# A change to a kernel

A Trainium2 kernel in raw Bass. Each change is traced through the code before it is run; then its result is given, and at the end why.

## The inputs

From the reference program:

~~~python
D_MODEL = 2048
BATCH = 1
SEQ = 256
DEPTH = 1
DN_HEADS = 16
DN_DK = 128
DN_DV = 128
DN_CONV = 4
DN_CHUNK = 64
DN_QK = DN_HEADS * DN_DK
DN_V = DN_HEADS * DN_DV
DA_HEADS = 16
DA_HEAD_DIM = 64
DA_V_DIM = 2 * DA_HEAD_DIM
DA_QK = DA_HEADS * 2 * DA_HEAD_DIM
DA_V = DA_HEADS * DA_V_DIM
Q_BLOCK = 128
D_FF = -(-8 * D_MODEL // (3 * 256)) * 256
DEEPNORM_ALPHA = (2 * DEPTH) ** 0.25
DEEPNORM_BETA = (8 * DEPTH) ** -0.25
LN_EPS = 1e-5
RMS_EPS = 1e-6
IN_SIZES = (DN_QK, DN_QK, DN_V, DN_V, DN_HEADS, DN_HEADS, DA_QK, DA_QK, DA_V, D_MODEL, D_MODEL)
D_IN = sum(IN_SIZES)
kernel_name = 'hybrid_gdn_diffattn_alibi_deepnorm'
_drawn_inputs = setup_inputs
def setup_inputs(seed: int = 0) -> dict:
    key = jax.random.key(seed)
    ks = jax.random.split(key, 16)
    f32 = jnp.float32
    bounds = _partition_bounds()
    def dense(k, shape, fan_in, gain=1.0):
        return jax.random.normal(k, shape, f32) * (gain * fan_in ** -0.5)
    col_scale = np.ones((D_IN,), np.float32)
    col_scale[bounds[2]:bounds[3]] = DEEPNORM_BETA
    col_scale[bounds[8]:bounds[9]] = DEEPNORM_BETA
    x = jax.random.normal(ks[0], (BATCH, SEQ, D_MODEL), f32)
    w_in = dense(ks[1], (DEPTH, D_MODEL, D_IN), D_MODEL) * jnp.asarray(col_scale)
    conv_w = dense(ks[2], (DEPTH, DN_CONV, 2 * DN_QK + DN_V), DN_CONV)
    a_log = jnp.log(jax.random.uniform(ks[3], (DEPTH, DN_HEADS), f32, 1.0, 16.0))
    dt = jnp.exp(jax.random.uniform(ks[4], (DEPTH, DN_HEADS), f32, math.log(1e-3), math.log(1e-1)))
    dt_bias = dt + jnp.log(-jnp.expm1(-dt))
    dn_norm_w = 1.0 + 0.02 * jax.random.normal(ks[5], (DEPTH, DN_DV), f32)
    da_lambda = 0.1 * jax.random.normal(ks[6], (DEPTH, 4, DA_HEAD_DIM), f32)
    da_norm_w = 1.0 + 0.02 * jax.random.normal(ks[7], (DEPTH, DA_V_DIM), f32)
    w_branch_a = dense(ks[8], (DEPTH, DN_V, D_MODEL), DN_V, DEEPNORM_BETA)
    w_branch_b = dense(ks[9], (DEPTH, DA_V, D_MODEL), DA_V, DEEPNORM_BETA)
    w_out = dense(ks[10], (DEPTH, D_MODEL, D_MODEL), D_MODEL, DEEPNORM_BETA)
    ln_g = 1.0 + 0.02 * jax.random.normal(ks[11], (DEPTH, 2, D_MODEL), f32)
    ln_b = 0.02 * jax.random.normal(ks[12], (DEPTH, 2, D_MODEL), f32)
    w_gate = dense(ks[13], (DEPTH, D_MODEL, D_FF), D_MODEL, DEEPNORM_BETA)
    w_up = dense(ks[14], (DEPTH, D_MODEL, D_FF), D_MODEL, DEEPNORM_BETA)
    w_down = dense(ks[15], (DEPTH, D_FF, D_MODEL), D_FF, DEEPNORM_BETA)
    return {'x': x, 'w_in': w_in, 'conv_w': conv_w, 'a_log': a_log, 'dt_bias': dt_bias,
            'dn_norm_w': dn_norm_w, 'da_lambda': da_lambda, 'da_norm_w': da_norm_w,
            'w_branch_a': w_branch_a, 'w_branch_b': w_branch_b, 'w_out': w_out,
            'ln_g': ln_g, 'ln_b': ln_b, 'w_gate': w_gate, 'w_up': w_up, 'w_down': w_down}
def setup_inputs(seed=0):
    import zlib
    import numpy as np
    out = dict(_drawn_inputs(seed))
    spreads = {}
    factors = {'a_log': 3.048, 'dn_norm_w': 8.0, 'da_lambda': 3.354, 'da_norm_w': 8.0}
    for name, (base, spread) in spreads.items():
        noise = np.random.default_rng([zlib.crc32(name.encode()), seed]).standard_normal(out[name].shape)
        drawn = base * np.exp(spread * noise) if base else spread * noise
        out[name] = __import__('jax').numpy.asarray(drawn.astype(out[name].dtype))
    for name, factor in factors.items():
        out[name] = (out[name] * factor).astype(out[name].dtype)
    return out
~~~

## The kernel

This version passes the check below. Parts that the changes do not touch are left out, as marked.

~~~python
import math
from contextlib import ExitStack
import numpy as np
import concourse.bass as bass
from concourse import mybir
F32 = mybir.dt.float32
I32 = mybir.dt.int32
F32R = mybir.dt.float32r
ALU = mybir.AluOpType
ACT = mybir.ActivationFunctionType
X = mybir.AxisListType.X
P = 128
D = 2048
SEQ = 256
TOK = SEQ // P
KC = D // P
HEADS = 16
HB = 4
NB = HEADS // HB
CH = 64
SB = 32
CONV = 4
D_FF = -(-8 * D // (3 * 256)) * 256
NG = 512
# ... lines 25 to 36 stand in the diff
O_HI, O_LO = 18, (19, 20)
MASK = (17, 18)
SCAN = 1
# ... lines 40 to 50 left out
TPG = KC // TK
# ... lines 52 to 54 left out
LAMBDA_INIT = 0.8 - 0.6 * math.exp(0.0)
# ... lines 56 to 59 left out
BODY = 4 * TPG
N_DN, N_DA = 0, NB * BODY
N_GB = N_DA + NB * BODY
N_BR = N_GB + BODY
N_OUT = N_BR + 2 * BODY
N_FFN = N_OUT + BODY
# ... lines 66 to 74 left out
PARAM = {}
_at = 0
for _n, _w in [("conv", NB * 3 * HB * CONV), ("dnw", P), ("daw", P), ("dt", HEADS), ("alog", HEADS)]:
    PARAM[_n] = (_at, _at + _w)
    _at += _w
NPARAM = _at
# ... lines 81 to 85 left out
def build(nc, xT, xrow, weights, w_ab, consts, early, params, lam_in, ln_in, out):
# ... lines 87 to 89 left out
    def sem(name):
        return ctx.enter_context(nc.semaphore(name))
    with ctx:
# ... lines 93 to 111 left out
        S = tmp("S", [P, HB, P])
        zs = tmp("zs", [P, 2, NG])
        stage = tmp("stage", [P, 4, 8, SB])
        oT = tmp("oT", [P, 4, 8, SB])
        dn.close()
        act_b = sb("act_b", [P, 2, KC, SEQ], F32R)
# ... lines 118 to 123 stand in the diff
        cst = sb("cst", [P, NCONST])
        par = sb("par", [P, NPARAM])
        scal = sb("scal", [P, NB, NSC])
# ... lines 127 to 129 left out
        sm = sb("sm", [P, 72])
# ... lines 131 to 137 left out
        hraw = sb("hraw", [P, TOK, NG])
        qT = sb("qT", [P, HB, SEQ])
        kT = sb("kT", [P, HB, SEQ])
        vda = sb("vda", [P, TOK, NG])
        soft = sb("soft", [P, 9 * P])
        pr = soft[:, 0:6 * P].rearrange("p (m n) -> p m n", m=2)
        pT = soft[:, 6 * P:9 * P]
        ln_flat = scal[:, :, :].rearrange("p j n -> p (j n)")
        ln_rows = ln_flat[0:SB, 0:P]
# ... lines 147 to 152 stand in the diff
            a, b = CONST[name]
            return cst[:, a:b]
# ... lines 155 to 157 left out
        ident = c("ident")
# ... lines 159 to 166 left out
        def bc(ap, n):
            return ap.unsqueeze(2).broadcast_to([P, ap.shape[1], n])
        def rep(ap, m):
            return ap.unsqueeze(1).broadcast_to([P, m, ap.shape[1]])
# ... lines 171 to 175 left out
        def flat(ap):
            return ap.rearrange("p a b -> p (a b)")
# ... lines 178 to 183 left out
        warm = flat(TTf[:, :, :])
        centre, sums = (flat(QKT[:, :, :])[:, i * P:(i + 1) * P] for i in range(2))
        vtok = flat(kT[:, :, :]).rearrange("p (a q x) -> p a q x", a=4, x=SB)
# ... lines 187 to 192 stand in the diff
        xf = [b[:, t, :].rearrange("p (q s) -> p q s", q=4) for b in (hraw, vda) for t in range(TOK)]
        vr8, vn8, od8 = units(vr), units(vn), units(od)
# ... lines 195 to 206 left out
        raw_full = [sem(f"raw_full{i}") for i in range(RING)]
        hi_done = sem("hi_done")
        lo_done = sem("lo_done")
        tile_used = sem("tile_used")
        evac = [sem("evac_even"), sem("evac_odd")]
        xt_full = [sem(f"xt_full{i}") for i in range(len(XP))]
        half_full = [sem(f"half_full{i}") for i in range(HALVED)]
        ab_full = sem("ab_full")
        first_hi = sem("first_hi")
        first_lo = sem("first_lo")
        zeros = sem("zeros")
        const_full = sem("const_full")
        sums_kept = sem("sums_kept")
# ... lines 220 to 225 stand in the diff
        xres_used = sem("xres_used")
        out_full = sem("out_full")
        x_hi = sem("x_hi")
        x_lo = sem("x_lo")
        once = """pe_passed pe_ab pe_abT act_ab2 dve_ab2 act_abT dve_two pe_sc0 act_pro dve_pro dve_sc0 act_tot dve_lam act_lam
            dve_lnT dve_x1 pe_x1T x1f act_x1T dve_x1T pe_y act_beta act_gc pe_gT act_gT act_var dve_var act_root act_sig act_xn pro_chain ln_chain""".split()
        counted = """pe_conv dve_raw dve_conv act_silu dve_cw act_tap
            dve_g act_past act_decay pe_ktok act_sqk dve_ktail pe_kk dve_at dve_t act_tt dve_x pe_x pe_p dve_p pe_t
# ... lines 234 to 240 stand in the diff
            def __init__(self, eng, sm_, base=0):
                self.eng, self.sem, self.base, self.n = eng, sm_, base, 0
            def mark(self, ins):
                self.n += 1
                ins.then_inc(self.sem, 1)
                return self.base + self.n
            def until(self, count):
                self.eng.wait_ge(self.sem, count)
            def __call__(self, ins):
                self.until(self.mark(ins))
        def by_block(dst):
            return dst.rearrange("p h (t a x) -> p (h t) a x", t=TOK, x=SB)
# ... lines 253 to 256 left out
        def hi(buf, k, n, t0=0, t1=SEQ):
            return buf[:, 0, bass.ds(k, n), t0:t1]
        def lo(buf, k, n, t0=0, t1=SEQ):
            return buf[:, 1, bass.ds(k, n), t0:t1]
# ... lines 261 to 282 left out
        def _(sp):
            def x_in(i):
                a, b = XP[i]
                sp.dma_start(xt(a, b), xT[a // 4, :, a % 4:a % 4 + b - a, :]).then_inc(xt_full[i], 16)
            def w_in(i):
                if i < HALVED:
                    sp.dma_start(raw[:, i, 0], weights[i][:, 0:NG]).then_inc(half_full[i], 16)
                    sp.dma_start(raw[:, i, 1], weights[i][:, NG:2 * NG]).then_inc(raw_full[i], 16)
                else:
                    sp.dma_start(raw[:, i].rearrange("p k n -> p (k n)"), weights[i]).then_inc(raw_full[i], 16)
# ... lines 293 to 296 left out
            sp.dma_start(w_first, w_ab.rearrange("p (k c) -> p k c", c=2 * HEADS)).then_inc(ab_full, 16)
            total = weights.shape[0]
            def later(m, rs=range(RING)):
                for r in rs:
                    sp.wait_ge(hi_done, RING * m + r - RING + 1)
                    sp.wait_ge(lo_done, RING * m + r - RING + 1)
# ... lines 303 to 307 left out
            sp.dma_start(cst[:, :], consts).then_inc(const_full, 16)
            sp.dma_start(par[:, :], params).then_inc(const_full, 16)
            sp.dma_start(vda[:, 0, 0:4 * CH], lam_in).then_inc(const_full, 16)
# ... lines 311 to 317 stand in the diff
            for i in range(6):
                later(out_m + i)
                if i == 1:
                    sp.wait_ge(N["dve_m"], 1 + NB)
                if 1 <= i < 5:
                    a = slice((i - 1) * NG, i * NG)
                    sp.dma_start(lnp[:, :, a], ln_in[0, :, :, a]).then_inc(ln_full, 16)
                if i in (3, 5):
                    g = (i + 1) // 2
                    sp.wait_ge(xres_used, g - 1)
                    sp.dma_start(xres[g % 2], xrow[g]).then_inc(xres_full[g % 2], 16)
# ... lines 329 to 331 left out
            sp.wait_ge(N["dve_x1"], 8)
            sp.dma_start(lnp, ln_in[1]).then_inc(ln_full, 16)
            for i in range(8):
                t, cq = divmod(i, 4)
                sp.wait_ge(N["dve_x1"], 8 + i + 1)
                sp.dma_start(out[0, t * P:(t + 1) * P, cq * NG:(cq + 1) * NG], y[:, t, cq * NG:(cq + 1) * NG]
                             ).then_inc(out_full, 16)
            sp.wait_ge(out_full, 16 * 8)
        @block.tensor
        def _(pe):
            def mm(o, l, r, start=True, stop=True):
                return nc.tensor.matmul(o, l, r, start=start, stop=stop)
# ... lines 344 to 358 left out
            def gemm_tile(n, q, a, k0, pair, last):
# ... lines 360 to 365 left out
                for k in range(TK):
                    for t in range(TOK):
                        xh = a[:, 0, k0 + k, t * P:(t + 1) * P]
                        xl = a[:, 1, k0 + k, t * P:(t + 1) * P]
                        first = k0 + k == 0
# ... lines 371 to 494 left out
            def dn_scan(j, s, alone=False):
# ... lines 496 to 538 left out
                if alone and s in OT_SLOTS:
                    t = OT_SLOTS.index(s)
                    pe.wait_ge(N["dve_oh"], 1 + 2 * j + t + 1)
                    for h in range(HB):
                        last = nc.tensor.transpose(B4[2 + t][:, h, :], od[:, t, h, :], ident)
                    last.then_inc(N["pe_oT"], 1)
# ... lines 545 to 560 stand in the diff
                            for m in range(2):
                                a = slice(m * CH, (m + 1) * CH)
# ... lines 563 to 584 stand in the diff
                for t in range(TOK):
                    for i in range(4):
                        last = nc.tensor.transpose(B4[t][:, i, :], hraw[:, t, i * P:(i + 1) * P], ident)
                last.then_inc(N["pe_mT"], 1)
            def body(n, g, a, mixes=(), before=None):
                for i in range(4):
                    pair = i % 2
                    pe.wait_ge(evac[pair], g + i // 2)
                    for q in range(TPG):
                        s = i * TPG + q
                        if before:
                            before(s)
                        gemm_tile(n + s, s, a, TK * q, pair, q == TPG - 1)
                        for mix in mixes:
                            mix(s)
# ... lines 600 to 610 left out
            def first_up(n, g):
                pe.wait_ge(evac[0], g)
# ... lines 613 to 622 left out
                            end.then_inc(tile_used, 1)
            def pair_of_groups(n, g, regs, x1=False):
                if x1:
# ... lines 626 to 634 stand in the diff
                pair_of_groups(N_BR + 2 * TPG * j, g0 + j, (act_a, act_b))
            def merged_ready(s):
# ... lines 637 to 647 left out
            for i in range(4):
                pe.wait_ge(evac[i % 2], g0 + NB + i // 2)
# ... lines 650 to 690 left out
        def _(act):
            def copy(o, i, scale=1.0):
                return nc.scalar.activation(o, i, ACT.Copy, scale=scale)
            def split(n, s):
                if isinstance(n, int) and n + s + AHEAD >= N_TILES:
                    return
                rounds, r = divmod(s + AHEAD, RING)
                act.wait_ge(raw_full[r], (16 // RING) * n + 16 * (rounds + 1))
                act.wait_ge(tile_used, n + s)
                copy(whi[:, r], raw[:, r]).then_inc(hi_done, 1)
# ... lines 701 to 769 left out
            def rows_out(pair, dst, func=ACT.Copy, scale=1.0):
                for t in range(TOK):
                    last = nc.scalar.activation(dst(t), pg[pair][t][:, :], func, scale=scale)
                last.then_inc(evac[pair], 1)
            def dn_evac(n, i, j):
# ... lines 775 to 779 left out
                elif i < 3:
# ... lines 781 to 786 left out
                    by_channel = flat(hraw[:, :, :]).rearrange("p (b h t i) -> p t h b i", b=4, h=HB, t=TOK)
# ... lines 788 to 795 left out
            def dn_conv(j, s):
                for kind, slots in enumerate(CONV_SLOTS):
                    if s in slots:
# ... lines 799 to 806 left out
                        for i in range(2):
                            h = 2 * half + i
                            last = nc.scalar.activation(cT[:, kind, h, :], conv_in(kind, h), ACT.Copy,
                                                        scale=cw[:, kind, h, CONV - 1:CONV])
# ... lines 811 to 825 left out
            def dn_build(j, s):
# ... lines 827 to 834 left out
                if s == 13:
                    act.wait_ge(N["pe_ktok"], 1 + j + 1)
                    act.wait_ge(N["dve_oh"], 1 + 2 * j)
                    for t in range(TOK):
                        for h in range(HB):
                            i = HB * t + h
                            last = nc.scalar.activation(QKT[:, i, :], B4[3 - 2 * t][:, h, :], ACT.Square,
                                                        accum_out=d_("ss")[:, i:i + 1])
# ... lines 843 to 868 left out
            def blocks_in(scratch, dst, full):
                for b in range(4):
                    act.dma_start(dst[b * SB:(b + 1) * SB], scratch[:, :, b].rearrange("a x (q i) -> x a q i", i=SB)
                                  ).then_inc(full, 16)
# ... lines 873 to 883 left out
            def dn_scan(j, s, alone=False):
# ... lines 885 to 888 left out
                if s == 1:
# ... lines 890 to 893 left out
                    copy(od[:, 0], B4[3]).then_inc(N["act_o0"], 1)
                if s == 5:
                    act.wait_ge(N["dve_o1"], 1 + j + 1)
                    nc.scalar.activation(QKT[:, :, :], od8, ACT.Square).then_inc(N["act_osq"], 1)
# ... lines 898 to 901 left out
                if alone and s - 1 in OT_SLOTS:
                    t = OT_SLOTS.index(s - 1)
                    act.wait_ge(N["pe_oT"], 1 + t + 1)
                    copy(hi(act_a, HB * j, HB, t * P, (t + 1) * P), B4[2 + t]).then_inc(N["act_oT"], 1)
            def body(n, evac_fn, mixes=()):
                for s in range(BODY):
                    split(n, s)
                    for mix in mixes:
                        mix(s)
                    if s % TPG == TPG - 1:
                        evac_fn(n + s + 1, s // TPG)
            body(0, lambda n, i: dn_evac(n, i, 0), [prologue, lambda s: dn_conv(0, s), lambda s: dn_build(0, s),
                                                    lambda s: v_moves(0, s)])
            with act.Fori(1, NB) as j:
# ... lines 916 to 931 stand in the diff
                if what == "g":
                    act.wait_ge(N["dve_oT"], 1 + 2 * NB)
                    rows_out(i % 2, lambda t: gates[:, 0, t, bass.ds(NG * j, NG)])
            def da_mix(j, s):
                for h, s0 in enumerate(HEAD_SLOTS):
                    if s == s0 + 1:
                        act.wait_ge(N["dve_mx"], 1 + HB * j + h + 1)
                        for r, (a, b) in enumerate([(0, P), (P, 3 * P)]):
                            for m in range(2):
                                i = 2 * r + m
                                last = nc.scalar.activation(pr[:, m, a:b], pr[:, m, a:b], ACT.Exp,
                                                            bias=sm[:, 28 + i:29 + i], accum_out=sm[:, 32 + i:33 + i])
                        last.then_inc(N["act_exp"], 1)
                for h, s0 in enumerate(HEAD_SLOTS):
# ... lines 946 to 978 stand in the diff
                for t in range(TOK):
                    copy(hi(buf, k, 4, t * P, (t + 1) * P), B4[t]).then_inc(N["act_mT"], 1)
            def split_turned(n, place):
                act.wait_ge(N["dve_turn"], 1 + n + 1)
                copy(hi(*place, 4), turned).then_inc(N["act_mT"], 2)
# ... lines 984 to 989 stand in the diff
            with act.Fori(1, NB) as j:
                pair_of_groups(N_BR + 2 * TPG * j, lambda: split_turned(j - 1, (act_x, 4 * (j - 1))))
# ... lines 992 to 1009 left out
            def round_x1(t, cq):
                i = 4 * t + cq
                act.wait_ge(N["x1f"], i + 1)
                copy(act_a[:, 0, 4 * cq:4 * cq + 4, t * P:(t + 1) * P], xf[i % 4]).then_inc(N["act_x1T"], 1)
# ... lines 1014 to 1049 left out
            def up(n, g, cnt, place, cq=None):
                first = isinstance(n, int) and n == N_FFN
# ... lines 1052 to 1081 left out
        def _(pool):
# ... lines 1083 to 1085 left out
            ch = Chain(pool, N["pool_chain"], 1)
# ... lines 1087 to 1096 left out
            def blocks_in(scratch, dst, full):
                for b in range(4):
                    pool.dma_start(dst[b * SB:(b + 1) * SB], scratch[:, :, b].rearrange("a x (q i) -> x a q i", i=SB)
                                   ).then_inc(full, 16)
            for j in range(NB + 1):
# ... lines 1102 to 1104 left out
                if j < NB:
# ... lines 1106 to 1108 left out
                    for i in range(2):
                        pool.wait_ge(c_kept, 16 * (2 * j + i + 1))
                        pool.wait_ge(N["dve_raw"], 1 + 2 * j + i)
# ... lines 1112 to 1120 stand in the diff
            def tt(o, a, b, op):
                return V.tensor_tensor(o, a, b, op)
            def ts(o, a, s1, op0, s2=None, op1=None):
# ... lines 1124 to 1126 left out
            def stt(o, a, s, b, op0, op1):
                return V.scalar_tensor_tensor(out=o, in0=a, scalar=s, in1=b, op0=op0, op1=op1)
            def seed(o, x):
                return ts(o.bitcast(I32), x.bitcast(I32), -0.5, ALU.mult, float(0x5F3759DF), ALU.add)
            def split(n, s):
                if isinstance(n, int) and n + s + AHEAD >= N_TILES:
                    return
                r = (s + AHEAD) % RING
                dve.wait_ge(hi_done, n + s + AHEAD + 1)
                dve.wait_ge(tile_used, n + s)
                tt(wlo[:, r], raw[:, r], whi[:, r], ALU.subtract).then_inc(lo_done, 1)
            def split_to(m, used, at):
                dve.wait_ge(hi_done, m + 1)
                dve.wait_ge(tile_used, used)
                tt(at[1], raw[:, m % RING], at[0], ALU.subtract).then_inc(lo_done, 1)
            pro = Chain(dve, N["pro_chain"])
            V.memset(warm[:, 0:NG], 0.0).then_inc(zeros, 1)
# ... lines 1144 to 1227 left out
            def dn_conv(j, s):
# ... lines 1229 to 1239 left out
                for kind, slots in enumerate(CONV_SLOTS):
# ... lines 1241 to 1245 left out
                    for back in range(1, CONV):
                        for i in range(2):
                            h = 2 * half + i
                            w = cw[:, kind, h, CONV - 1 - back:CONV - back]
                            dst = cT[:, kind, h, back:SEQ]
# ... lines 1251 to 1321 left out
            blocks_in = hraw[:, :, :].rearrange("p t (c b x) -> p t c b x", c=4, x=SB)
            def blocks_out(dst):
                return dst.rearrange("p c (t a x) -> p t c a x", t=TOK, x=SB)
            def dn_scan(j, s, ch, alone=False):
# ... lines 1326 to 1379 left out
                if alone and s - 1 in OT_SLOTS:
                    t = OT_SLOTS.index(s - 1)
                    dve.wait_ge(N["act_oT"], 1 + 2 * j + t + 1)
                    tt(lo(act_a, HB * j, HB, t * P, (t + 1) * P), B4[2 + t],
                       hi(act_a, HB * j, HB, t * P, (t + 1) * P), ALU.subtract).then_inc(N["dve_oT"], 1)
            def body(n, mixes=()):
                for s in range(BODY):
                    split(n, s)
                    for mix in mixes:
                        mix(s)
            def chained(name, base, fn, j, links, slots=BODY, **more):
                ch = Chain(dve, N[name], 1 + base)
                def run(s):
                    fn(j, s, ch, **more)
                    if s == slots - 1:
                        assert ch.n == links, (name, ch.n)
                return run
# ... lines 1397 to 1401 left out
            def da_mix(j, s, ch):
                if s == 0:
                    a0 = CONST["slopes"][0]
                    ch(V.tensor_copy(sm[:, 44:48].unsqueeze(1), cst[:, a0:a0 + HEADS].rearrange(
                        "p (j h) -> p j h", j=NB)[:, bass.ds(j, 1), :]))
# ... lines 1407 to 1413 stand in the diff
                        ins.then_inc(N["dve_s1"], 1)
                        dve.wait_ge(N["dve_s1"], 1 + HB * j + h + 1)
                        V.tensor_reduce(sm[:, 24:26], pr[:, :, 0:P], X, ALU.max)
                        ch(V.tensor_reduce(sm[:, 26:28], pr[:, :, P:3 * P], X, ALU.max))
                        ts(sm[:, 28:32], sm[:, 24:28], -1.0, ALU.mult).then_inc(N["dve_mx"], 1)
                    if s == s0 + 2:
                        dve.wait_ge(N["act_exp"], 1 + HB * j + h + 1)
                        ch(V.reciprocal(sm[:, 36:40], sm[:, 32:36]))
                        ch(ts(sm[:, 37:40:2], sm[:, 37:40:2], lam[:, 0:1], ALU.mult))
# ... lines 1423 to 1432 stand in the diff
                        ch(ts(sm[:, 42:44], sm[:, 40:42], 1.0 / P, ALU.mult, RMS_EPS, ALU.add))
# ... lines 1434 to 1457 stand in the diff
                        ins = V.transpose(out[b * SB:(b + 1) * SB, :, :, a, :], blocks_in[a * SB:(a + 1) * SB, :, :, b, :])
# ... lines 1459 to 1469 stand in the diff
                    dve.wait_ge(N["act_mT"], 1 + 2 * cnt + t + 1)
                    ins = tt(lo(buf, k, 4, t * P, (t + 1) * P), B4[t], hi(buf, k, 4, t * P, (t + 1) * P), ALU.subtract)
                ins.then_inc(N["dve_mT"], 1)
            def turn_blocks(cnt, s, place):
# ... lines 1474 to 1484 left out
                if s == TURN_HI + 1:
                    dve.wait_ge(N["act_mT"], 1 + 2 * cnt + 2)
                    tt(lo(*place, 4), turned, hi(*place, 4), ALU.subtract).then_inc(N["dve_mT"], 1)
# ... lines 1488 to 1498 stand in the diff
                        ins.then_inc(evac[0], 1)
# ... lines 1500 to 1506 stand in the diff
            dve.wait_ge(N["act_sig"], 6)
            branch(N_BR, 0, False)
# ... lines 1509 to 1633 left out
            def up(n, g, cnt, place, cq=None):
                first = isinstance(n, int) and n == N_FFN
# ... lines 1636 to 1750 left out
    order = [(n, j) for j in range(NB) for n in ("k", "v", "q", "z")]
# ... lines 1752 to 1798 left out
~~~

## The check

Each version is built for the chip and then run in the instruction-level simulator with its race detector on. The run must end, and the outputs must be finite and agree with the reference within bounds. A version can fail by a data race, a semaphore race, a deadlock, NaN or inf, wrong values, a read of memory that it has not written, or a refusal by the build. The simulator fills memory that was never written with NaN and refuses most reads of bytes that still belong to an earlier tile.

## Change 1, to the kernel above

~~~diff
--- before.py
+++ after.py
@@ -25,12 +25,12 @@
 TK = 2
 CONV_SLOTS = [(8, 10), (24, 25), (29, 30)]
 RAW_SLOTS = (21, 28)
-DA_TURN = [{19: 5, 20: 2, 21: 5, 22: 4}, {25: 3, 26: 4, 28: 4, 29: 3, 30: 2}]
+DA_ROWS = (20, 28)
 DA_TURN_FIRST = [{s: 2 for s in range(8, 16)}, {s: 2 for s in range(16, 24)}]
-HEAD_SLOTS = [0, 6, 12, 18]
-PV_SLOTS = [5, 11, 17, 23]
-OH_SLOTS = [9, 15, 21, 27]
-OT2_SLOTS = [11, 17, 23, 29]
+HEAD_SLOTS = [0, 5, 10, 15]
+PV_SLOTS = [9, 14, 19, 24]
+OH_SLOTS = [13, 18, 23, 28]
+OA_SLOT, OA_HI, OA_LAST = 0, 6, 29
 CONV_LINKS, BUILD_LINKS, SCAN_LINKS, DA_LINKS = 12, 20, 7, 25
 OT_SLOTS = (12, 14)
 O_SCALED, O_BLOCKS, V_BLOCKS = 11, 12, 27
@@ -118,6 +118,7 @@
         gates = sb("gates", [P, 2, TOK, D])
         y = gates[:, 0]
         lnp = gates[:, 1]
+        late = gates[:, 1].rearrange("p t d -> p (t d)")
         raw = sb("raw", [P, RING, TK, NG])
         whi = sb("whi", [P, RING, TK, NG], F32R)
         wlo = sb("wlo", [P, RING, TK, NG], F32R)
@@ -147,6 +148,9 @@
         lnT = ln_flat[:, P:P + SB]
         turned = soft[:, 0:4 * SEQ].rearrange("p (c s) -> p c s", c=4)
         oh = sb("oh", [P, TOK, P])
+        def gate_b(i):
+            return late[:, i * TOK * NG:(i + 1) * TOK * NG]
+        oh_all = gate_b(3).rearrange("p (q d) -> p q d", d=P)
         pg = [[ctx.enter_context(nc.psum_tensor(f"pg{a}{t}", [P, NG], F32)) for t in range(TOK)] for a in range(2)]
         B = [ctx.enter_context(nc.psum_tensor(f"B{i}", [P, NG], F32)) for i in range(4)]
         def c(name):
@@ -187,6 +191,24 @@
         turn_v, turn_o, turn_c = (nc.dram_tensor(n, (4, SB, 4, 8 * SB), F32).ap() for n in ("turn_v", "turn_o", "turn_c"))
         moved = flat(qT[:, :, :]).rearrange("p (a q i) -> p a q i", a=4, i=SB)
         rawT = flat(vda[:, :, :]).rearrange("p (h s) -> p h s", h=HB)
+        turn_q, turn_w = (nc.dram_tensor(n, (4, SB, 4, 8 * SB), F32).ap() for n in ("turn_q", "turn_w"))
+        turn_p = nc.dram_tensor("turn_p", (4, SB, 4, 3 * SB), F32).ap()
+        def landed(buf):
+            return flat(buf[:, :, :]).rearrange("p (a q x) -> p a q x", a=4, x=SB)
+        def last_four(jj):
+            return isinstance(jj, int) and jj == NB - 1
+        def p_at(jj, a, b):
+            return (flat(hraw[:, :, :]) if last_four(jj) else gate_b(1))[:, a * P:b * P]
+        def p_rows(jj):
+            return p_at(jj, 0, 3)
+        def p_spare(jj):
+            return p_at(jj, 3, 5)
+        def p_land(jj):
+            return p_at(jj, 5, 8).rearrange("p (a m i) -> p a m i", a=4, i=SB)
+        def o_rows(jj):
+            return flat(hraw[:, :, :]) if last_four(jj) else gate_b(0)
+        def o_land(jj):
+            return landed(qT) if last_four(jj) else gate_b(2).rearrange("p (a q x) -> p a q x", a=4, x=SB)
         sums_out = nc.dram_tensor("sums_out", (NB, 8 * P), F32).ap()
         def xt(a, b):
             return xt4[a // 4][:, a % 4:a % 4 + b - a, :]
@@ -220,6 +242,7 @@
         sums_full = sem("sums_full")
         v_kept, v_full, o_kept, o_full = (sem(n) for n in ("v_kept", "v_full", "o_kept", "o_full"))
         c_kept, c_full = sem("c_kept"), sem("c_full")
+        q_kept, q_full, p_kept, p_full, w_kept, w_full = (sem(n) for n in "q_kept q_full p_kept p_full w_kept w_full".split())
         ln_full = sem("ln_full")
         lnT_full = sem("lnT_full")
         xres_full = [sem("xres_full0"), sem("xres_full1")]
@@ -234,7 +257,7 @@
             pe_p21 act_p21 pe_x21 act_x21 dve_vS dve_v pe_kq dve_qk
             pe_z dve_vn pe_so act_s act_o0 pe_ks dve_r pe_o1 dve_o1 pe_qtok act_osq act_sqq
             dve_oh dve_oS pe_oT act_oT dve_oT
-            dve_qkT pe_s dve_s1 dve_mx act_exp dve_pd pe_pT act_pT pe_pv act_oss dve_oh2 pe_oT2
+            dve_qkT pe_s dve_s1 dve_mx act_exp dve_pd dve_pT pe_pv act_oss dve_oh2 dve_qkS dve_wS
             act_oT2 dve_oT2 dve_m pe_mT dve_turn act_mT dve_mT dve_qs pool_rs dve_ss pool_rinv dve_os pool_os pool_chain conv_chain build_chain scan_chain da_chain gain_chain""".split()
         N = {n: sem(n) for n in once + counted}
         class Chain:
@@ -311,7 +334,7 @@
             later(1, range(2, RING))
             with sp.Fori(2, out_m) as m:
                 later(m)
-            sp.wait_ge(N["dve_oT2"], 1 + HEADS)
+            sp.wait_ge(N["dve_oT2"], 1 + NB)
             sp.dma_start(ln_rows, ln_in[0, 0, :, :].rearrange("a (c p) -> (a c) p", p=P)).then_inc(lnT_full, 16)
             for g in range(2):
                 sp.dma_start(xres[g], xrow[g]).then_inc(xres_full[g], 16)
@@ -545,16 +568,18 @@
             def da_mix(j, s):
                 for h, s0 in enumerate(HEAD_SLOTS):
                     if s == PV_SLOTS[h]:
-                        pe.wait_ge(N["act_pT"], 1 + HB * j + h + 1)
-                        pe.wait_ge(N["dve_oh2"], 1 + HB * j + h)
+                        pe.wait_ge(N["dve_pT"], 1 + HB * j + h + 1)
+                        pe.wait_ge(N["dve_oh2"], 1 + HB * j + max(h - 1, 0))
                         pe.wait_ge(N["dve_oT"], 1 + 2 * NB)
-                        mm(B[3][:, 0:P], pT[:, 0:P], vda[:, 0, h * P:(h + 1) * P])
-                        mm(B[3][:, P:2 * P], pT[:, P:2 * P], vda[:, 0, h * P:(h + 1) * P], True, False)
-                        mm(B[3][:, P:2 * P], pT[:, 2 * P:3 * P], vda[:, 1, h * P:(h + 1) * P], False, True
+                        o = B[3 if h % 2 == 0 else 0]
+                        mm(o[:, 0:P], pT[:, 0:P], vda[:, 0, h * P:(h + 1) * P])
+                        mm(o[:, P:2 * P], pT[:, P:2 * P], vda[:, 0, h * P:(h + 1) * P], True, False)
+                        mm(o[:, P:2 * P], pT[:, 2 * P:3 * P], vda[:, 1, h * P:(h + 1) * P], False, True
                            ).then_inc(N["pe_pv"], 1)
                 for h, s0 in enumerate(HEAD_SLOTS):
                     if s == s0:
-                        pe.wait_ge(N["dve_qkT"], 1 + 2 * j + 2)
+                        pe.wait_ge(N["dve_qkT"], 1 + 2)
+                        pe.wait_ge(N["dve_qkS"], 1 + 2 * j)
                         pe.wait_ge(N["dve_s1"], 1 + HB * j + h)
                         pe.wait_ge(N["dve_oT"], 1 + 2 * NB)
                         for t in range(TOK):
@@ -563,22 +588,6 @@
                                 last = mm(B[1 + m][:, t * P:t * P + (t + 1) * P],
                                           qT[a, h, t * P:(t + 1) * P], kT[a, h, 0:(t + 1) * P])
                         last.then_inc(N["pe_s"], 1)
-                    if s == s0 + 4:
-                        pe.wait_ge(N["dve_pd"], 1 + HB * j + h + 1)
-                        pe.wait_ge(N["dve_oT2"], 1 + HB * j + max(h - 1, 0))
-                        pe.wait_ge(N["dve_oT"], 1 + 2 * NB)
-                        for i in range(3):
-                            last = nc.tensor.transpose(B[0][:, i * P:(i + 1) * P], pr[:, 0, i * P:(i + 1) * P], ident)
-                        last.then_inc(N["pe_pT"], 1)
-                for h in range(HB):
-                    if s == OT2_SLOTS[h]:
-                        pe.wait_ge(N["dve_oh2"], 1 + HB * j + h + 1)
-                        pe.wait_ge(N["dve_oT2"], 1 + HB * j + h)
-                        pe.wait_ge(N["act_pT"], 1 + HB * j + min(h + 2, HB))
-                        pe.wait_ge(N["dve_oT"], 1 + 2 * NB)
-                        for t in range(TOK):
-                            last = nc.tensor.transpose(B[0][:, t * P:(t + 1) * P], oh[:, t, :], ident)
-                        last.then_inc(N["pe_oT2"], 1)
             def turn_rows(cnt, n):
                 pe.wait_ge(N["dve_m"], 1 + cnt + 1)
                 pe.wait_ge(N["dve_mT"], 1 + cnt)
@@ -626,9 +635,10 @@
                     first_up(n, g)
                 for i in range(1 if x1 else 0, 2):
                     pe.wait_ge(evac[i], g)
+                    if isinstance(n, int) and n == N_BR and i == 1:
+                        pe.wait_ge(N["dve_oT2"], 1 + NB)
                     for q in range(TPG):
                         gemm_tile(n + i * TPG + q, q, regs[i], TK * q, i, q == TPG - 1)
-            pe.wait_ge(N["dve_oT2"], 1 + HEADS)
             g0 = 4 * NB + 2
             pair_of_groups(N_BR, g0, (act_a, act_b))
             with pe.Fori(1, NB) as j:
@@ -916,16 +926,29 @@
                 body(BODY * j, lambda n, i: dn_evac(n, i, j), [lambda s: dn_scan(j - 1, s), lambda s: dn_conv(j, s),
                                                                lambda s: dn_build(j, s), lambda s: v_moves(j, s),
                                                                lambda s: o_moves(j - 1, s)])
+            def rows_away(buf, scratch, kept):
+                act.dma_start(scratch.rearrange("a x b c -> (a x) (b c)"), buf).then_inc(kept, 16)
             def da_evac(n, i, j, first):
                 act.wait_ge(tile_used, n)
                 what = ("q", "k", "v", "g")[i] if first else ("g", "q", "k", "v")[i]
-                if what == "q":
+                if first and what == "q":
                     act.wait_ge(c_kept, 32 * NB)
-                    act.wait_ge(N["dve_qkT"], 1 + 2 * j)
                     rows_out(i % 2, lambda t: hraw[:, t, :], scale=CH ** -0.5)
-                if what == "k":
-                    act.wait_ge(N["dve_qkT"], 1 + 2 * j + 1)
+                if first and what == "k":
+                    act.wait_ge(N["dve_qkT"], 1 + 1)
                     rows_out(i % 2, lambda t: hraw[:, t, :])
+                if not first and what in "qk":
+                    which = "qk".index(what)
+                    act.wait_ge(N["dve_qkT"], 1 + 2)
+                    if which or not isinstance(j, int):
+                        act.wait_ge(q_kept, 16 * (2 * j + which - 2))
+                    by_channel = flat(hraw[:, :, :]).rearrange("p (b h t i) -> p t h b i", b=4, h=HB, t=TOK)
+                    for t in range(TOK):
+                        last = nc.scalar.activation(by_channel[:, t], pg[i % 2][t][:, :].rearrange("p (h b i) -> p h b i", h=HB, b=4),
+                                                    ACT.Copy, scale=CH ** -0.5 if what == "q" else 1.0)
+                    last.then_inc(evac[i % 2], 1)
+                    act.wait_ge(evac[i % 2], 2 * NB + 2 * j + which + 1)
+                    rows_away(flat(hraw[:, :, :]), turn_q, q_kept)
                 if what == "v":
                     act.wait_ge(N["pe_pv"], 1 + HB * j)
                     rows_out(i % 2, lambda t: vda[:, t, :])
@@ -946,33 +969,64 @@
                     if s == PV_SLOTS[h]:
                         act.wait_ge(N["pe_pv"], 1 + HB * j + h + 1)
                         for t in range(TOK):
-                            last = nc.scalar.activation(pr[:, 1, t * P:(t + 1) * P], B[3][:, t * P:(t + 1) * P],
-                                                        ACT.Square, accum_out=sm[:, 40 + t:41 + t])
+                            last = nc.scalar.activation(p_spare(j)[:, t * P:(t + 1) * P],
+                                                        B[3 if h % 2 == 0 else 0][:, t * P:(t + 1) * P], ACT.Square,
+                                                        accum_out=sm[:, 40 + t:41 + t])
                         last.then_inc(N["act_oss"], 1)
-                    if s == s0 + 4:
-                        act.wait_ge(N["pe_pT"], 1 + HB * j + h + 1)
-                        act.wait_ge(N["pe_pv"], 1 + HB * j + h)
-                        copy(pT[:, :], B[0][:, 0:3 * P]).then_inc(N["act_pT"], 1)
-                    if s == OT2_SLOTS[h]:
-                        act.wait_ge(N["pe_oT2"], 1 + HB * j + h + 1)
-                        copy(hi(act_b, HB * j + h, 1), B[0][:, 0:SEQ].unsqueeze(1)).then_inc(N["act_oT2"], 1)
+            def blocks_back(scratch, dst, full):
+                for b in range(4):
+                    act.dma_start(dst[b * SB:(b + 1) * SB], scratch[:, :, b].rearrange("a x (q i) -> x a q i", i=SB)
+                                  ).then_inc(full, 16)
+            def oa_write(b):
+                act.wait_ge(N["dve_wS"], 1 + b + 1)
+                rows_away(o_rows(b), turn_w, w_kept)
+            def oa_read(b):
+                act.wait_ge(w_kept, 16 * (b + 1))
+                if isinstance(b, int) and b == NB - 1:
+                    act.wait_ge(N["pe_s"], 1 + HEADS)
+                act.wait_ge(N["dve_oT2"], 1 + b)
+                blocks_back(turn_w, o_land(b), w_full)
+            def oa_hi(b):
+                act.wait_ge(w_full, 64 * (b + 1))
+                copy(by_block(hi(act_b, HB * b, HB)), o_land(b).rearrange("p a q x -> p q a x")).then_inc(N["act_oT2"], 1)
+            def oa_moves(b, s):
+                if s == OA_SLOT + 1:
+                    oa_write(b)
+                if s == OA_SLOT + 3:
+                    oa_read(b)
+                if s == OA_HI:
+                    oa_hi(b)
+            def oa_last(s):
+                if s == OA_LAST + 1:
+                    oa_write(NB - 1)
             body(N_DA, lambda n, i: da_evac(n, i, 0, True),
                  [lambda s: dn_scan(NB - 1, s, True)])
-            with act.Fori(1, NB) as j:
+            body(N_DA + BODY, lambda n, i: da_evac(n, i, 1, False), [lambda s: da_mix(0, s)])
+            with act.Fori(2, NB) as j:
                 body(N_DA + BODY * j, lambda n, i: da_evac(n, i, j, False),
-                     [lambda s: da_mix(j - 1, s)])
+                     [lambda s: da_mix(j - 1, s), lambda s: oa_moves(j - 2, s)])
             def gb_evac(n, i):
                 act.wait_ge(tile_used, n)
-                rows_out(i % 2, lambda t: gates[:, 1, t, NG * i:NG * i + NG], ACT.Copy if i < 2 else ACT.Sigmoid)
+                if i == 0:
+                    act.wait_ge(w_kept, 16 * (NB - 1))
+                    act.wait_ge(N["dve_qkS"], 1 + 2 * (NB - 1))
+                if i == 1:
+                    act.wait_ge(p_kept, 16 * HB * (NB - 1))
+                    act.wait_ge(N["dve_pT"], 1 + HB * (NB - 1))
+                if i == 2:
+                    act.wait_ge(N["dve_oT2"], 1 + NB - 1)
+                if i == 3:
+                    act.wait_ge(N["dve_wS"], 1 + NB)
+                rows_out(i % 2, lambda t: gate_b(i)[:, NG * t:NG * (t + 1)], ACT.Copy if i < 2 else ACT.Sigmoid)
             def gates_late(s):
                 if 24 <= s < 30:
                     a, i = divmod(s - 24, 4)
                     if s == 24:
                         act.wait_ge(evac[0], 4 * NB + 2)
                         act.wait_ge(evac[1], 4 * NB + 1)
-                    g = gates[:, a, :, NG * i:NG * i + NG]
+                    g = gate_b(i) if a else gates[:, 0, :, NG * i:NG * i + NG]
                     nc.scalar.activation(g, g, ACT.Sigmoid).then_inc(N["act_sig"], 1)
-            body(N_GB, gb_evac, [lambda s: da_mix(NB - 1, s), gates_late])
+            body(N_GB, gb_evac, [lambda s: da_mix(NB - 1, s), lambda s: oa_moves(NB - 2, s), oa_last, gates_late])
             def turn_rows(n, place):
                 buf, k = place
                 act.wait_ge(N["pe_mT"], 1 + n + 1)
@@ -984,6 +1038,10 @@
             def pair_of_groups(n, after):
                 for s in range(2 * TPG):
                     split(n, s)
+                    if after is None and s == 0:
+                        oa_read(NB - 1)
+                    if after is None and s == 3:
+                        oa_hi(NB - 1)
                     if s == TURN_HI and after:
                         after()
             pair_of_groups(N_BR, None)
@@ -1112,9 +1170,30 @@
                         blocks_in(turn_c, moved, c_full)
                     pool.wait_ge(v_kept, 16 * (j + 1))
                     blocks_in(turn_v, vtok, v_full)
-            for i in range(HEADS):
+            def os_root(i):
                 pool.wait_ge(N["dve_os"], 1 + i + 1)
                 root(sm[:, 48:50], sm[:, 42:44]).then_inc(N["pool_os"], 1)
+            def qk_back(n):
+                pool.wait_ge(q_kept, 16 * (n + 1))
+                pool.wait_ge(N["dve_qkS"], 1 + n)
+                blocks_in(turn_q, gate_b(0).rearrange("p (a q i) -> p a q i", a=4, i=SB), q_full)
+            for i in range(HEADS):
+                j, h = divmod(i, HB)
+                pool.wait_ge(N["dve_pd"], 1 + i + 1)
+                if i:
+                    pool.wait_ge(p_full, 64 * i)
+                pool.dma_start(turn_p.rearrange("a x b c -> (a x) (b c)"), p_rows(j)).then_inc(p_kept, 16)
+                pool.wait_ge(p_kept, 16 * (i + 1))
+                pool.wait_ge(N["dve_pT"], 1 + i)
+                blocks_in(turn_p, p_land(j), p_full)
+                if h:
+                    os_root(i - 1)
+                if h == HB - 1:
+                    if j < NB - 1:
+                        qk_back(2 * j)
+                    os_root(i)
+                    if j < NB - 1:
+                        qk_back(2 * j + 1)
         @block.vector
         def _(dve):
             V = nc.vector
@@ -1407,7 +1486,7 @@
                 for h, s0 in enumerate(HEAD_SLOTS):
                     if s == s0:
                         dve.wait_ge(N["pe_s"], 1 + HB * j + h + 1)
-                        dve.wait_ge(N["act_oss"], 1 + HB * j + h)
+                        dve.wait_ge(N["dve_pd"], 1 + HB * j + h)
                         for m in range(2):
                             ins = stt(pr[:, m, :], c("negdist"), sm[:, 44 + h:45 + h], B[1 + m][:, 0:3 * P],
                                       ALU.mult, ALU.add)
@@ -1423,10 +1502,18 @@
                         for r, (a, b) in enumerate([(0, P), (P, 3 * P)]):
                             ins = ts(pr[:, 1, a:b], pr[:, 1, a:b], sm[:, 37 + 2 * r:38 + 2 * r], ALU.mult)
                         ch(ins)
-                        for r, (a, b) in enumerate([(0, P), (P, 3 * P)]):
-                            ins = stt(pr[:, 0, a:b], pr[:, 0, a:b], sm[:, 36 + 2 * r:37 + 2 * r], pr[:, 1, a:b],
-                                      ALU.mult, ALU.subtract)
+                        if not (isinstance(j, int) and HB * j + h == 0):
+                            dve.wait_ge(p_kept, 16 * (HB * j + h))
+                        for m in range(3):
+                            x0, x1 = (pr[:, i, m * P:(m + 1) * P].rearrange("p (b i) -> p b i", i=SB) for i in range(2))
+                            r = min(m, 1)
+                            ins = stt(p_rows(j).rearrange("p (b m i) -> p m b i", b=4, i=SB)[:, m], x0,
+                                      sm[:, 36 + 2 * r:37 + 2 * r], x1, ALU.mult, ALU.subtract)
                         ins.then_inc(N["dve_pd"], 1)
+                    if s == s0 + 8:
+                        dve.wait_ge(p_full, 64 * (HB * j + h + 1))
+                        dve.wait_ge(N["pe_pv"], 1 + HB * j + h)
+                        V.transpose(pT.rearrange("p (m a x) -> p a m x", a=4, x=SB), p_land(j)).then_inc(N["dve_pT"], 1)
                 for h in range(HB):
                     if s == PV_SLOTS[h]:
                         dve.wait_ge(N["act_oss"], 1 + HB * j + h + 1)
@@ -1434,24 +1521,44 @@
                         seed(sm[:, 48:50], sm[:, 42:44]).then_inc(N["dve_os"], 1)
                     if s == OH_SLOTS[h]:
                         dve.wait_ge(N["pool_os"], 1 + HB * j + h + 1)
-                        dve.wait_ge(N["pe_oT2"], 1 + HB * j + h)
-                        ch(tt(oh[:, :, :], B[3][:, 0:SEQ].rearrange("p (t d) -> p t d", t=TOK), bc(sm[:, 48:50], P),
+                        dve.wait_ge(N["dve_wS"], 1 + j)
+                        o = oh_all[:, 2 * h:2 * h + 2, :]
+                        ch(tt(o, B[3 if h % 2 == 0 else 0][:, 0:SEQ].rearrange("p (t d) -> p t d", t=TOK), bc(sm[:, 48:50], P),
                               ALU.mult))
-                        stt(oh[:, :, :], oh[:, :, :], 1.0 - LAMBDA_INIT, rep(par[:, slice(*PARAM["daw"])], TOK),
+                        stt(o, o, 1.0 - LAMBDA_INIT, rep(par[:, slice(*PARAM["daw"])], TOK),
                             ALU.mult, ALU.mult).then_inc(N["dve_oh2"], 1)
-                    if s == OT2_SLOTS[h]:
-                        dve.wait_ge(N["act_oT2"], 1 + HB * j + h + 1)
-                        tt(lo(act_b, HB * j + h, 1), B[0][:, 0:SEQ].unsqueeze(1), hi(act_b, HB * j + h, 1), ALU.subtract
-                           ).then_inc(N["dve_oT2"], 1)
-            def da_turns(j, s, first):
-                for which, slots in enumerate(DA_TURN_FIRST if first else DA_TURN):
+            def oa_rows(b):
+                dve.wait_ge(N["dve_oh2"], 1 + HB * (b + 1))
+                if last_four(b):
+                    dve.wait_ge(p_kept, 16 * HEADS)
+                V.transpose(o_rows(b).rearrange("p (b q x) -> p q b x", b=4, x=SB),
+                            oh_all.rearrange("p q (b x) -> p q b x", x=SB)).then_inc(N["dve_wS"], 1)
+            def oa_lo(b):
+                dve.wait_ge(N["act_oT2"], 1 + b + 1)
+                tt(by_block(lo(act_b, HB * b, HB)), o_land(b).rearrange("p a q x -> p q a x"), by_block(hi(act_b, HB * b, HB)),
+                   ALU.subtract).then_inc(N["dve_oT2"], 1)
+            def oa_turn(b, s):
+                if s == OA_SLOT:
+                    oa_rows(b)
+                if s == OA_HI + 1:
+                    oa_lo(b)
+            def oa_last(s):
+                if s == OA_LAST:
+                    oa_rows(NB - 1)
+            def qk_rows(j, s):
+                if s in DA_ROWS:
+                    which = DA_ROWS.index(s)
+                    dve.wait_ge(q_full, 64 * (2 * j + which - 1))
+                    dve.wait_ge(N["pe_s"], 1 + HB * j)
+                    V.transpose((qT, kT)[which][:, :, :].rearrange("p h (t a x) -> p a (h t) x", t=TOK, x=SB),
+                                gate_b(0).rearrange("p (a q i) -> p a q i", a=4, i=SB)).then_inc(N["dve_qkS"], 1)
+            def da_turns(s):
+                for which, slots in enumerate(DA_TURN_FIRST):
                     if s not in slots:
                         continue
                     at = sum(n for k, n in slots.items() if k < s)
                     if at == 0:
-                        g = which if first else which + 1
-                        dve.wait_ge(evac[g % 2], 2 * NB + 2 * j + g // 2 + 1)
-                        dve.wait_ge(N["pe_s"], 1 + HB * j)
+                        dve.wait_ge(evac[which], 2 * NB + 1)
                     out = blocks_out((qT, kT)[which][:, :, :])
                     for i in range(at, at + slots[s]):
                         a, b = divmod(i, 4)
@@ -1459,11 +1566,13 @@
                     if i == 15:
                         ins.then_inc(N["dve_qkT"], 1)
             body(N_DA, [chained("scan_chain", SCAN_LINKS * (NB - 1), dn_scan, NB - 1, SCAN_LINKS,
-                                alone=True), lambda s: da_turns(0, s, True)])
-            with dve.Fori(1, NB) as j:
-                body(N_DA + BODY * j, [chained("da_chain", DA_LINKS * (j - 1), da_mix, j - 1, DA_LINKS),
-                                       lambda s: da_turns(j, s, False)])
-            body(N_GB, [chained("da_chain", DA_LINKS * (NB - 1), da_mix, NB - 1, DA_LINKS)])
+                                alone=True), da_turns])
+            body(N_DA + BODY, [chained("da_chain", 0, da_mix, 0, DA_LINKS), lambda s: qk_rows(1, s)])
+            with dve.Fori(2, NB) as j:
+                body(N_DA + BODY * j, [lambda s: oa_turn(j - 2, s),
+                                       chained("da_chain", DA_LINKS * (j - 1), da_mix, j - 1, DA_LINKS),
+                                       lambda s: qk_rows(j, s)])
+            body(N_GB, [lambda s: oa_turn(NB - 2, s), chained("da_chain", DA_LINKS * (NB - 1), da_mix, NB - 1, DA_LINKS), oa_last])
             def turn_rows(cnt, place):
                 buf, k = place
                 for t in range(TOK):
@@ -1488,11 +1597,13 @@
             def branch(n, j, turn):
                 for s in range(2 * TPG):
                     split(n, s)
+                    if s == 4 and not turn:
+                        oa_lo(NB - 1)
                     if turn:
                         turn_blocks(j - 1, s, (act_x, 4 * (j - 1)))
                     if s == TPG - 1:
                         dve.wait_ge(tile_used, n + s + 1)
-                        dve.wait_ge(N["dve_qkT"], 1 + 2 * NB)
+                        dve.wait_ge(w_kept, 16 * NB)
                         dve.wait_ge(N["dve_turn"], 1 + j)
                         for t in range(TOK):
                             ins = tt(hraw[:, t, :], pg[0][t][:, :], gates[:, 0, t, bass.ds(NG * j, NG)], ALU.mult)
@@ -1500,7 +1611,7 @@
                     if s == 2 * TPG - 1:
                         dve.wait_ge(tile_used, n + s + 1)
                         for t in range(TOK):
-                            ins = tt(vda[:, t, :], pg[1][t][:, :], gates[:, 1, t, bass.ds(NG * j, NG)], ALU.mult)
+                            ins = tt(vda[:, t, :], pg[1][t][:, :], late[:, bass.ds(TOK * NG * j + NG * t, NG)], ALU.mult)
                         ins.then_inc(evac[1], 1)
                         dve.wait_ge(evac[1], 4 * NB + 2 + j + 1)
                         tt(hraw[:, :, :], hraw[:, :, :], vda[:, :, :], ALU.add).then_inc(N["dve_m"], 1)
~~~

### Trace

**Step 1, the hunks in order.**
- Constants: `HEAD_SLOTS` 0,5,10,15; `PV_SLOTS` 9,14,19,24; `OH_SLOTS` 13,18,23,28; `DA_ROWS` 20,28; the OT2 slots go.
- `late`, `gate_b(i)`: four 1024-column quarters of `gates[:, 1]`. `oh_all` is quarter 3.
- DRAM scratch `turn_q`, `turn_w`, `turn_p`; views `p_rows`, `p_spare`, `p_land` (quarter 1, or hraw for the last group); `o_rows` (quarter 0 or hraw); `o_land` (quarter 2 or qT).
- Semaphores q/p/w kept and full, `dve_pT`, `dve_qkS`, `dve_wS`. SP's `dve_oT2` wait becomes 1+NB.
- PE: PV alternates B[3] and B[0]; both kinds of PE transpose go; the `dve_oT2` wait moves to i == 1 of N_BR.
- ACT: q/k evacuated by channel and sent to `turn_q`; the o moves; `gb_evac` and `gates_late` on the new layout.
- Pool: P moves, `os_root`, `qk_back`.
- DVE: `p_rows` writes, P transposes, `oa_rows`, `oa_lo`, `qk_rows`; `branch` reads `late`.

**Step 2, P layout.** DVE writes `p_rows` as (b m i), 4·3·32 = 384 columns. The DMA gives scratch[a,x,b,(m i)]. `blocks_in` gives land[b·32+x, a, m, i] = P[a·32+x, m, b·32+i]. The 32×32 transpose puts that at pT[b·32+i, m, a·32+x], the full transpose. Quarter 1 holds 3+2+3 blocks of 128 = 1024, so the views are disjoint.

**Step 3, P reuse.** Is `p_rows` overwritten early? `dve.wait_ge(p_kept, 16 * (HB * j + h))` closes it. Is `turn_p` overwritten while being read? `pool.wait_ge(p_full, 64 * i)` precedes the write. Is `p_land`? `pool.wait_ge(N["dve_pT"], 1 + i)`. Is pT? DVE waits `pe_pv` 1+HB·j+h.

**Step 4, PSUM.** PV(h) reuses the bank of h−2. The wait 1+HB·j+max(h−1,0) gives oh2 through head h−2, and for h = 0 the whole previous group. Before that oh2, DVE waited for `act_oss`, so ACT's reads are over too. Score banks 1 and 2 remain under `dve_s1`.

**Step 5, deadlock by slots.** Group 0, with DVE slots: pd at 2,7,12,17; pT at 8,13,18,23; os at 9,14,19,24; oh at 13,18,23,28. Pool i=1 needs pd 2 (slot 7) and pT 1 (slot 8), then `os_root(0)` needs slot 9. DVE's slot 13 needs `p_full` 128 and `pool_os` 1, both issued by then. Pool i=3 needs pd 4 (17), pT 3 (18) and os 3 (19), then `qk_back(0)` needs `q_kept` 16 (ACT slot 15). DVE's slot 20 waits on that one. `os_root(3)` needs slot 24, `qk_back(1)` needs ACT slot 23 and `dve_qkS` from slot 20, and slot 28 follows. No cycle. Links: 1 + 4·6 = 25 matches `DA_LINKS`.

**Step 6, evac counts.** In body j the q group is i=1 on evac[1], reaching 2·NB+2j+1; k is i=2 on evac[0], reaching 2·NB+2j+2. Both match `2 * NB + 2 * j + which + 1`.

**Step 7, quarter 0.** It holds `o_rows` and the q/k landing. Can `qk_back` land on `o_rows(j-2)` before it is sent? ACT waits `w_kept` in `oa_read` at slot 3 and issues the q DMA only after slot 15; Pool waits for that DMA's `q_kept`. Ordered. In the other direction, DVE's slot 0 follows its own `qk_rows` reads. In the gate body, i=0 waits `w_kept` 48 and six `dve_qkS`; i=1 waits `p_kept` 192; i=2 waits `oT2` 3; i=3 waits `wS` 4. All are reachable before ACT slots 7, 15, 23 and 31.

**Step 8, turn_w.** `oa_write(b+1)` comes after `oa_hi(b)`, which waited `w_full` 64(b+1), so the earlier readback is over. The last `o_rows` (hraw) is guarded by `p_kept` 256 and later by `w_kept` 64 in `branch`; qT as landing by `pe_s` 1+16. PE's branch b waits `dve_oT2` 1+NB, and DVE supplies it at slot 4.

**Step 9, turn_q.** One scratch serves q and k. Does anything hold the k write until the q readback is over? The write is `rows_away(flat(hraw[:, :, :]), turn_q, q_kept)` at ACT slot 23. Its waits are `tile_used`, `dve_qkT` 3, `q_kept` 16·(2j−1) and its own evac. `q_kept` says that q's write into `turn_q` landed; it says nothing about Pool's four reads, which raise `q_full`. ACT never waits on `q_full`. Body 1: q written at slot 15; `qk_back(0)` can be issued only after DVE's slot 19 (`dve_os` 3); k written at slot 23.

**Step 10, an indirect order?** Only DVE waits on `q_full`, in `qk_rows` at slot 20. ACT at slot 23 needs `tile_used` n+24, so PE must finish tile 23, whose low part DVE makes in slot 23−AHEAD. AHEAD's value is left out. `split` waits `tile_used` n+s before refilling the ring place of tile s+AHEAD; that is exactly the required count when AHEAD = RING−1, and `later(1, range(2, RING))` with `16 // RING` points to RING = 4, so AHEAD = 3. Tile 23 is then split at DVE slot 20, and `split(n, s)` runs before the mixes, thus before the `q_full` wait. PE has no mix at slots 20 to 23, and ACT has none there waiting on later DVE work. SP's refill of tile 26 needs only low tile 22. So nothing orders the four reads of `turn_q` with the k write. With AHEAD = 2 the split at slot 21 would follow the wait and close it.

**Step 11, the other direction.** The next body's q write against the k readback: DVE's slot 28 waits `q_full`, then splits many tiles that ACT's slot 15 depends on. Ordered. The two DMAs of step 9 come from different queues; the Trainium skill's DMA page says nothing orders DMAs except the completion semaphore, so issue timing gives no help.

**Step 12, o layout.** `o_land`[b·32+x, a, q, i] = oh[a·32+i, q, b·32+x], with q = 2h+t matching `by_block`. The q/k layout gives qT[b·32+i, h, t, a, x] likewise. Values are right if the order holds.

**Step 13, weighing.** Layouts, counts and slots close. The unguarded access is the k write into `turn_q` over q's readback, in each DA body from 1 to 3. It depends on the unseen AHEAD, which the ring arithmetic puts at 3. The forecast is a data race in DRAM; if AHEAD is smaller, the version would pass.

Verdict before the run: it fails with a data race (chance of passing: 33 in 100).

### Result

The version failed with a data race.

~~~text
RaceCondition: Single-core race (core 0)
WRITE(turn_q) without proper synchronization with prior op READ(turn_q) that updates q_full to 16, but this WRITE only waited on q_full >= 0. Both are SDMA packets (numbered per (queue, engine) ring, over the whole run, in the order their producers registered them): prior is packets on SWDGE queue 0 (qPoolDynamic) engines 0,1,2,3,4,5,6,7,8,9,10,11,12,13,14,15 (#68 on engine 0); current is packets on HWDGE queue of Activation (qActDynamicHW) engines 0,1,2,3,4,5,6,7,8,9,10,11,12,13,14,15 (#33 on engine 0): different DMA queues, and nothing but a waited semaphore orders packets across queues. Rem [cut]
Prior Instruction I-10754 :  PL DMACopy wait:S[dve_qkS]>=1 out=[dt.float32@gates_set+4096:[[8192, 32], [256, 4], [1, 256]]] in=[dt.float32@turn_q_set:[[1024, 32], [32768, 4], [1, 256]]] queue=qPoolDynamic mode=Copy oob_is_err=True cce_op=AluOpType.bypass single_packet=False ant_dge_precooked=False  update:S[q_full]+=16
Current Instruction I-8625 : ACT DMACopy wait:S[evac_even]>=12 out=[dt.float32@turn_q_set:[[1024, 128], [1, 1024]]] in=[dt.float32@hraw_set:[[1024, 128], [1, 1024]]] queue=qActDynamicHW mode=Copy oob_is_err=True cce_op=AluOpType.bypass single_packet=False ant_dge_precooked=True  update:S[q_kept]+=16
~~~

## Trying a fix

Step 9 found this fault. The prior READ is Pool's first `blocks_in` DMA of `qk_back(0)`, updating `q_full`; the current WRITE, whose wait is `evac_even` 12, is body 1's k `rows_away`. ACT must wait for all four reads, `q_full` 64, before reusing `turn_q`.

~~~diff
--- before.py
+++ after.py
@@ -943,4 +943,5 @@
                     if which or not isinstance(j, int):
                         act.wait_ge(q_kept, 16 * (2 * j + which - 2))
+                        act.wait_ge(q_full, 64 * (2 * j + which - 2))
                     by_channel = flat(hraw[:, :, :]).rearrange("p (b h t i) -> p t h b i", b=4, h=HB, t=TOK)
                     for t in range(TOK):
~~~

Write n = 2j+which-2 into `turn_q` now follows 64·n increments, four reads per earlier write. The next increments need this write's `q_kept`, so the count is exact. In body 1, `qk_back(0)` needs `dve_os` 3 from DVE slot 19 and ACT work before slot 23, so no cycle appears. The q writes wait for a readback of the previous body. The main risk is a second race, in the other moved buffers, hidden until now. Chance of passing: 76 in 100.

The patched version failed with a data race.

~~~text
RaceCondition: Single-core race (core 0)
WRITE(gates) without proper synchronization with prior op READ(gates) which is DVE instruction #749, but this WRITE is only synchronized with DVE instructions through #748.
Prior Instruction I-12495 : DVE StreamTranspose wait:S[pe_s]>=5 out=[dt.float32@kT_set:[[1024, 128], [32, 4], [128, 8], [1, 32]]] in=[dt.float32@gates_set+4096:[[8192, 128], [1, 1024]]]  update:S[dve_qkS]++1
Current Instruction I-12526 : DVE StreamTranspose wait:S[dve_oh2]>=R[DVE_tmp_12523] out=[dt.float32@gates_set+4096:[[8192, 128], [32, 8], [256, 4], [1, 32]]] in=[dt.float32@gates_set+7168:[[8192, 128], [1, 1024]]]  update:S[dve_wS]++1
~~~

### A second try, on top of the first

The first fault is gone: the run passes body 1's k write to `turn_q` and meets another race in `gates`. The prior READ, DVE instruction #749, waits `pe_s` 5, that is 1+HB·1, and writes `kT`: it is `qk_rows(1, 28)`, reading `gate_b(0)`. The current WRITE, updating `dve_wS`, is `oa_rows(0)` at slot 0 of body 2, into `o_rows`, which is `gate_b(0)`. Step 7 took DVE's program order as enough, but the message counts DVE only through #748; #749's `dve_qkS` increment was never waited for. Group b's rows go out in body b+2, after 2·(b+1) such reads, so DVE must wait `dve_qkS` 1+2·(b+1). The last group writes `hraw`, and 9 would exceed the final 7, so its branch keeps only its own wait. The other new reuses by DVE have a wait on the earlier access, among them `dve_pd`, `dve_wS`, `pe_pv` or `act_oss`.

~~~diff
--- before.py
+++ after.py
@@ -1533,4 +1533,6 @@
                 if last_four(b):
                     dve.wait_ge(p_kept, 16 * HEADS)
+                else:
+                    dve.wait_ge(N["dve_qkS"], 1 + 2 * (b + 1))
                 V.transpose(o_rows(b).rearrange("p (b q x) -> p q b x", b=4, x=SB),
                             oh_all.rearrange("p q (b x) -> p q b x", x=SB)).then_inc(N["dve_wS"], 1)
~~~

The waits are for 3, 5 and 7 with b = 0, 1, 2, each supplied by slot 28 of the body just before, so they cannot deadlock. They cover the read the message names and its repeats, including the one before the gate body. The last group's `hraw` is ordered by `p_kept` 256 and, for `p_land`, through `pe_pv` and `act_oss`. What remains is a hazard around buffers whose lines are left out, or wrong values in the moved layouts. Chance of passing: 77 in 100.

The patched version passed the check.

The pass confirms both waits together; that the second suffices without the first was not run, and the patched version was not run on a chip. The patch removes both reported races and keeps the whole change. The runs do not show that a chip would meet the second one: the read and the write are both in DVE's in-order queue, so the `dve_qkS` wait may only satisfy the check. It gives up an overlap: the `q_full` wait also holds the evacuation into `hraw`, where only `rows_away` needs it. "was never waited for" is too wide: PE and Pool wait for `dve_qkS` 3, but DVE did not.

## Why change 1 failed

Issue timing does not order DMAs from different queues, and a waited completion semaphore does; the first message and the Trainium skill's DMA page both point to that wait. Before the change q and k did not pass through DRAM: DVE transposed them out of `hraw`, and ACT's wait for `dve_qkT` held the next evacuation.

The second rule comes from the second message: the check counts earlier DVE instructions as over up to some number, here #748, so a wait, direct or through a chain, must cover the completion of the reading instruction or of a later DVE compute instruction, or an explicit drain of DVE must stand between the two. A place later in DVE's program does not suffice for a write over what that instruction reads. Before the change DVE did not write that half of `gates` in the DA bodies.

On a chip k rows could overwrite q rows before they are read, giving a wrong `qT`; that is harm in principle, not run.

The trace in hindsight. Step 9 decided the first fault: `q_kept` covers q's write and not Pool's reads. Its numbers recount: `q_kept` 16·(2j−1) is 16 at j = 1, and the k write is at slot 23.

Step 10 rested on an unprinted `AHEAD`, inferred as 3 from `RING`; its alternative of 2 would have carried the `q_full` wait through tile 23. The result agrees with 3 but does not print it. The result settles the doubt that some tile dependency might order the pair.

Step 7 closed the other direction too early. "DVE's slot 0 follows its own `qk_rows` reads" is true as program order, but the second run refused it as synchronization. Step 13 repeated that the rest closes and named no second fault, which the first race hid. The direction that step 7 argued through `w_kept` and `q_kept` stood in the run of the patched version. That run does not test step 11's order by itself, because the added `q_full` wait also holds the next body's q write until the k readback is over.

To carry over. When one DRAM scratch carries two transfers in turn, and the first transfer's reads and the second write go out on different DMA queues, check that the second write's issuer waits, directly or through a chain, for the completion count of the first transfer's reads. The count of the first write does not cover them. When an engine overwrites a buffer that it read itself, look for a wait that covers the completion of that read, or of a later compute instruction of the same engine, or for an explicit drain between the two; program order alone did not pass the check.
